# A change to a kernel

A Trainium2 kernel in raw Bass. Each change is traced through the code before it is run; then its result is given, and at the end why.

## The inputs

From the reference program:

~~~python
D_MODEL = 1024
BATCH = 1
SEQ = 256
DEPTH = 1
CHUNK = 64
Q_BLOCK = 128
N_MEM = 256
EPS = 1e-6
HG_HEADS = 4
HG_DK = 128
HG_DV = 128
HG_WIDTH = HG_HEADS * HG_DK
FOX_HEADS = 8
FOX_DH = 64
FOX_WIDTH = FOX_HEADS * FOX_DH
MEM_HEADS = 4
MEM_DH = 128
MEM_WIDTH = MEM_HEADS * MEM_DH
N_BRANCH = 3
D_FF = 2816
CONV_W = 3
IN_SPLITS = (HG_WIDTH, HG_WIDTH, HG_WIDTH, HG_WIDTH,
             FOX_WIDTH, FOX_WIDTH, FOX_WIDTH, FOX_HEADS,
             MEM_WIDTH, N_BRANCH * D_MODEL)
IN_COLS = 4 * HG_WIDTH + 3 * FOX_WIDTH + FOX_HEADS + MEM_WIDTH + N_BRANCH * D_MODEL
HEAD_DIM = 64
N_DIFF_HEADS = (D_MODEL // 2) // (2 * HEAD_DIM)
N_DIL_HEADS = (D_MODEL // 2) // HEAD_DIM
DIFF_WIDTH = N_DIFF_HEADS * 2 * HEAD_DIM
DIL_WIDTH = N_DIL_HEADS * HEAD_DIM
MIX_WIDTH = DIFF_WIDTH + DIL_WIDTH
D_FF_2 = 256 * ((8 * D_MODEL // 3 + 255) // 256)
DILATED_CONFIGS = ((128, 1), (512, 4), (2048, 16))
NUM_BUCKETS = 32
MAX_DISTANCE = 2048
_drawn_inputs = setup_inputs
def setup_inputs(seed=0):
    out = dict(first_inputs(seed))
    for name, value in second_inputs(seed + 1).items():
        if name != "x":
            out[name + "_2"] = value
    return out
def setup_inputs(seed=0):
    import zlib
    import numpy as np
    out = dict(_drawn_inputs(seed))
    spreads = {}
    factors = {'norm_mix_g': 3.459,
     'norm_mem_g': 8.0,
     'hgrn_lb_logits': 8.0,
     'hgrn_norm_g': 6.749,
     'fox_f_bias': 3.678,
     'fox_q_norm_g': 8.0,
     'fox_k_norm_g': 8.0,
     'mem_q_norm_g': 8.0,
     'mem_k_norm_g': 8.0,
     'norm_ffn_g': 11.135,
     'ffn_conv_b': 15.35,
     'ffn1_norm_2': 10.194,
     'lambda_q1_2': 200.0,
     'lambda_k2_2': 200.0,
     'ffn2_norm_2': 30.248,
     'mix_norm_2': 8.0,
     'lambda_k1_2': 64.0,
     'lambda_q2_2': 3.655,
     'subln_gain_2': 64.0,
     'rel_bias_2': 24.784}
    for name, (base, spread) in spreads.items():
        noise = np.random.default_rng([zlib.crc32(name.encode()), seed]).standard_normal(out[name].shape)
        drawn = base * np.exp(spread * noise) if base else spread * noise
        out[name] = __import__('jax').numpy.asarray(drawn.astype(out[name].dtype))
    for name, factor in factors.items():
        out[name] = (out[name] * factor).astype(out[name].dtype)
    return out
~~~

## The kernel

This version passes the check below. Parts that the changes do not touch are left out, as marked.

~~~python
import concourse.bass as bass
from concourse import mybir
from concourse.alu_op_type import AluOpType as ALU
from contextlib import ExitStack
F32 = mybir.dt.float32
F32R = mybir.dt.float32r
U8 = mybir.dt.uint8
I32 = mybir.dt.int32
ACT = mybir.ActivationFunctionType
AXX = mybir.AxisListType.X
EPS = 1e-6
ROOT = 1024 ** -0.5
# ... lines 13 to 19 stand in the diff
GAINS = ("norm_mix_g", "norm_ffn_g", "ffn1_norm_2", "mix_norm_2", "ffn2_norm_2", "norm_mem_g")
EIGHT = tuple(range(8))
MAGIC = float(0x5F3759DF)
HEADS = [("fq", 0), ("fk", 0), ("fq", 1), ("fk", 1), ("mq", 0), ("mq", 1), ("mk", 0), ("mk", 1)]
MAPS1 = [("fox", h) for h in range(8)] + [("mem", h) for h in range(4)]
MAPS2 = [("diff", h, j) for h in range(4) for j in (0, 1)] + [("dil", h) for h in range(8)]
# ... lines 26 to 29 left out
    def take(self):
        self.n += 1
        return self.banks[(self.n - 1) % len(self.banks)]
class Tiles:
    def __init__(self):
        self.at, self.full, self.free = {}, [0] * 8, [0] * 8
    def take(self, key, b, full=True):
        before = self.free[b]
        self.full[b] += full
        self.free[b] += 1
        self.at[key] = (b, self.full[b], self.free[b])
        return before
class Count:
    def __init__(self, sem):
        self.sem, self.n = sem, 0
    def next(self):
        self.n += 1
        return self.sem, 1
    def now(self):
        return self.sem, self.n
def ffn_plan(f, wa, a0, wv, v0, wd):
    seq = []
# ... lines 52 to 63 left out
def weight_plan(I):
# ... lines 65 to 75 left out
    branches = [[(("br", bi, u), block(I[name], 0, 512, 512 * u, 512)) for u in range(2)]
                for bi, name in enumerate(("w_br_hgrn", "w_br_fox", "w_br_mem"))]
    plan += branches[0][:1]
    plan += [(("mk", u), cols(I["mem_kv_w"], 256 * u)) for u in range(2)]
# ... lines 80 to 92 left out
def heads(x, n):
    return x.rearrange("p (h d) -> p h d", h=n)
def build(nc, plan, I, out):
    ctx = ExitStack()
    with ctx:
        def sb(name, n, dt=F32, parts=128):
            return ctx.enter_context(nc.sbuf_tensor(name, [parts, n], dt))
        def sem(name):
            return ctx.enter_context(nc.semaphore(name))
        NR, NS = 3, 3
        raw = [sb(f"raw{i}", 2048) for i in range(NR)]
        wh = [sb(f"wh{i}", 2048, F32R) for i in range(NS)]
        wl = [sb(f"wl{i}", 2048, F32R) for i in range(NS)]
        hTh, hTl = sb("hTh", 2048, F32R), sb("hTl", 2048, F32R)
# ... lines 107 to 113 stand in the diff
        Am, Ax = sb("Am", 1024), sb("Ax", 512)
        Iv, Sg, Vt, Vm = sb("Iv", 1024), sb("Sg", 1024), sb("Vt", 1024), sb("Vm", 1024)
# ... lines 116 to 121 stand in the diff
        bank = [ctx.enter_context(nc.psum_tensor(f"ps{i}", [128, 512], F32)) for i in range(8)]
        used = [0]
        def small(n):
            used[0] += n
            assert used[0] <= 640
            return sm[:, used[0] - n:used[0]]
        raw_in = [sem(f"raw_in{i}") for i in range(NR)]
        xt_in, w0_in = ([sem(f"{name}{p}") for p in range(4)] for name in ("xt_in", "w0_in"))
        w1_in = [sem(f"w1_in{p}") for p in range(2)]
        x_in, c_in, gt_in, vt_in, fb_in, lam_in, masks_in, mem_in, mt_in, gain_in, bias_in, out_st = (
            sem(n) for n in ("x_in", "c_in", "gt_in", "vt_in", "fb_in", "lam_in", "masks_in", "mem_in", "mt_in", "gain_in",
                             "bias_in", "out_st"))
        xt_hi, xt_lo, mt_hi, mt_lo = (sem(n) for n in ("xt_hi", "xt_lo", "mt_hi", "mt_lo"))
        w0_hi, w0_lo, w1_hi, w1_lo = (sem(n) for n in ("w0_hi", "w0_lo", "w1_hi", "w1_lo"))
        ps_full = [sem(f"ps_full{b}") for b in range(8)]
        ps_free = [sem(f"ps_free{b}") for b in range(8)]
        w_hi, w_lo, turn_hi, down_done, half_done = (sem(n) for n in ("w_hi", "w_lo", "turn_hi", "down_done", "half_done"))
        rstd_made, diag_made, ones_set = (sem(n) for n in ("rstd_made", "diag_made", "ones_set"))
# ... lines 140 to 145 stand in the diff
        dec_sub, dec_exp, dec_mul = (sem(n) for n in ("dec_sub", "dec_exp", "dec_mul"))
        ch_sub, ch_exp, ch_mul = (sem(n) for n in ("ch_sub", "ch_exp", "ch_mul"))
        ho_sq, ho_sum, ho_rs, ya_made = (sem(n) for n in ("ho_sq", "ho_sum", "ho_rs", "ya_made"))
        lg_neg, lg_abs, lg_exp, lg_one, lg_ln, lf_made = (
            sem(n) for n in ("lg_neg", "lg_abs", "lg_exp", "lg_one", "lg_ln", "lf_made"))
        fk_made, fq_made, zero_set = (sem(n) for n in ("fk_made", "fq_made", "zero_set"))
        lf_clear = sem("lf_clear")
        mem_sq, mem_rs, gate_sig = (sem(n) for n in ("mem_sq", "mem_rs", "gate_sig"))
        h_sq, h_sum, h_made = (sem(n) for n in ("h_sq", "h_sum", "h_made"))
        guard, pv_done, comb_made = sem("guard"), sem("pv_done"), sem("comb_made")
        bias_neg, bias_made = sem("bias_neg"), sem("bias_made")
        oa_sq, oa_sum, oa_done, sub_made = (sem(n) for n in ("oa_sq", "oa_sum", "oa_done", "sub_made"))
        mrg_fox, mrg_all, m_hi, m_lo = (sem(n) for n in ("mrg_fox", "mrg_all", "m_hi", "m_lo"))
        cv_in, cv_out, ff_act, ff_y, y_hi, y_lo = (sem(n) for n in ("cv_in", "cv_out", "ff_act", "ff_y", "y_hi", "y_lo"))
        fin_sq, fin_hn, fin_rs, fin_a, fin_v = (sem(n) for n in ("fin_sq", "fin_hn", "fin_rs", "fin_a", "fin_v"))
        fin_pre, fin_root = sem("fin_pre"), sem("fin_root")
        ident = C[:, C_ID:C_ID + 128]
# ... lines 163 to 167 left out
        Q, K, G, E0, E1 = (HG[:, 1024 * j:1024 * j + 1024] for j in range(5))
        E = (E0, E1)
        Qf, Kf = (Q, Iv[:, :]), (K, Vm[:, :])
        Qa, KA = (BIGT[:, 4096:5120], E1), BIGT[:, 5120:6144]
        Qb, KB = (Q, G), K
        ROW = (slice(0, 64), slice(64, 128))
        merged, times = BIGT[:, 0:2048], K[:, 0:256]
        y_b, y_c, OA, OB = Iv, Sg, Sg, Iv
        PT2 = PT + [Hn[:, 512 * j:512 * j + 512] for j in range(4)]
        lam4, lamp = Ax[:, 0:256], Ax[:, 256:384]
        final_gain = Q
# ... lines 179 to 192 left out
        def head_cols(name, u):
            if name in ("fq", "fk"):
                return slice(16 * u + 8 * (name == "fk"), 16 * u + 8 * (name == "fk") + 8)
            return slice(4 * u + 8 * (name == "mk"), 4 * u + 8 * (name == "mk") + 4)
# ... lines 197 to 200 left out
        U = {key: i for i, (key, _) in enumerate(plan)}
        NU = len(plan)
        tiles = Tiles()
        at = tiles.at
# ... lines 205 to 207 left out
        def full(key):
            return ps_full[at[key][0]], at[key][1]
        def free(key):
            return ps_free[at[key][0]], at[key][2]
        def emptied(key):
            return ps_free[at[key][0]], 1
# ... lines 214 to 223 left out
        def turned(a, i):
            return PT[i % 2] if a == 0 else PT[i // 2 % 2] if i < 8 else PT2[i % 6]
# ... lines 226 to 241 left out
        def by_token(n):
            return RB[:, :].unsqueeze(1).to_broadcast([128, n, 256])
        def pe_program(pe):
            W, T = Banks(0, 1), Banks(2, 3, 4, 5)
            WF = Banks(0, 1, 6, 7)
            def take(key, b, filled=True):
                before = tiles.take(key, b, filled)
                if before:
                    pe.wait_ge(ps_free[b], before)
                return bank[b]
            def weights(i):
                pe.wait_ge(w_lo, i + 1)
            def three(o, lw, rw, ks, first, last, ready=None):
                (lh, ll), (rh, rl) = lw, rw
                for k in ks:
                    for j, (l, r) in enumerate(((lh, rh), (lh, rl), (ll, rh))):
# ... lines 258 to 276 left out
            def rows_out(key, banks, mid=None):
# ... lines 278 to 285 left out
                ins.then_inc(ps_full[b], 1)
                unit_end[i] = full(key)
            def toks_out(key, banks, src=hT_at, ready=None, mid=None):
# ... lines 289 to 296 left out
                ins.then_inc(ps_full[b], 1)
                unit_end[i] = full(key)
            def turn(key, src, p, n, split=True):
                b = T.take()
# ... lines 301 to 303 left out
                for q in range(4):
                    k, m = 2 * p + q // 2, q % 2
                    ins = pe.transpose(t[:, q * 128:q * 128 + 128], src[:, m * n + k * 128:m * n + k * 128 + 128], ident)
                ins.then_inc(ps_full[b], 1)
# ... lines 308 to 310 left out
            def spread(k):
                b = T.take()
# ... lines 313 to 319 left out
                ins.then_inc(ps_full[b], 1)
            def norm_pair(key0, key1, k):
                keys = (key0, key1)
                bs = [[WF.take(), WF.take()] for _ in range(2)]
                for half, ks in enumerate(((4, 5, 6, 7), (0, 1, 2, 3))):
                    for j in range(2):
                        i = U[keys[j]]
                        for m in range(2):
                            b = bs[j][m]
                            t = bank[b] if half else take(keys[j] + (m,), b)
# ... lines 330 to 333 left out
                            if half:
                                ins.then_inc(ps_full[b], 1)
# ... lines 336 to 342 left out
            i, bs = U["hf", 0], [WF.take(), WF.take()]
            ts = [take(("hf", 0, m), bs[m]) for m in range(2)]
            for n in range(4):
                pe.wait_ge(*((w0_lo, n + 1) if n < 3 else (w_lo, 1)))
                for m in range(2):
                    ins = three(ts[m][:, 0:256], weight_left(i, 256, m * 128), right(hT_at), (2 * n, 2 * n + 1), n == 0,
                                n == 3, (lambda k: (xt_lo, k + 2)) if m == 0 else None)
                    if n == 3:
                        ins.then_inc(ps_full[bs[m]], 1)
# ... lines 352 to 354 left out
            for m in range(2):
                for n, ks in enumerate((EIGHT[0:4], EIGHT[4:8])):
# ... lines 357 to 359 left out
            ins.then_inc(ps_full[b], 1)
# ... lines 361 to 363 left out
            rows_out(("hq", 1), T)
# ... lines 365 to 371 left out
            ins.then_inc(ps_full[b], 1)
            unit_end[i] = full("ff")
            toks_out(("hi", 0), WF)
            b = T.take()
            t = take("fft", b)
            pe.wait_ge(*free("ff"))
            for m in range(2):
                ins = pe.transpose(t[:, m * 8:m * 8 + 8], F2[0:8, m * 128:m * 128 + 128], ident[0:8, 0:8])
# ... lines 380 to 405 stand in the diff
                pe.wait_ge(ch_mul, 8)
                for h in range(4):
                    ins = pe.matmul(t[:, h * 128:h * 128 + 128], E1[:, h * 256:h * 256 + 128],
                                    E1[:, h * 256 + 128:h * 256 + 256], start=True, stop=True)
                ins.then_inc(ps_full[b], 1)
            def hgrn_out():
# ... lines 412 to 418 stand in the diff
                    for h in range(4):
                        o = t[:, h * 128:h * 128 + 128]
                        iv = [Iv[:, j * 512 + h * 128:j * 512 + h * 128 + 128] for j in range(2)]
                        if m == 1:
                            pe.matmul(o, Ax[:, h * 128:h * 128 + 128], iv[0], start=True, stop=False)
                        ins = pe.matmul(o, Am[:, (2 * h + m) * 128:(2 * h + m) * 128 + 128], iv[m], start=m == 0, stop=True)
                    ins.then_inc(ps_full[6 + m], 1)
# ... lines 426 to 433 left out
            b = T.take()
# ... lines 435 to 438 left out
            pe.matmul(t[:, 128:256], diag[:, 128:256], tri, start=False, stop=True).then_inc(ps_full[b], 1)
            def score_operands(a, i, m, n):
                if a == 0 and i >= 8:
                    kb, q, k = i - 8, G, Am
# ... lines 443 to 451 left out
            def scores(a, i):
                b = T.take()
# ... lines 454 to 461 left out
                elif a == 0:
                    if i % 2 == 0:
                        pe.wait_ge(*free(("ht", "mq", (i - 8) // 2)))
                        pe.wait_ge(*free(("ht", "mk", (i - 8) // 2)))
# ... lines 466 to 475 left out
                ins.then_inc(ps_full[b], 1)
            def turns(a, i):
                b = T.take()
# ... lines 479 to 485 left out
                for j, (m, kb) in enumerate(blocks(a, i)):
                    o = cuts(a, i)[m][0] + kb * 128
                    ins = pe.transpose(t[:, j * 128:j * 128 + 128], src[:, o:o + 128], ident)
                ins.then_inc(ps_full[b], 1)
            def values(a, i):
                if a == 0:
# ... lines 492 to 494 left out
                    at_o = lambda m: bank[6 + m][:, h * n:h * n + n]
# ... lines 496 to 502 left out
                elif MAPS2[i][0] == "diff":
                    h = MAPS2[i][1]
                    ob = bank[OBANK["diff", h]]
# ... lines 506 to 510 left out
                else:
                    h = MAPS2[i][1]
                    g, q = h // 4, h % 4
                    ob = bank[OBANK["dil", g]]
# ... lines 515 to 520 left out
                for m in range(2):
                    js = [(j, kb) for j, (m2, kb) in enumerate(blocks(a, i)) if m2 == m]
                    for x, (j, kb) in enumerate(js):
# ... lines 524 to 536 left out
            def branch(bi, u, half, src, ready=None):
# ... lines 538 to 545 left out
                ins.then_inc(ps_full[b], 1)
# ... lines 547 to 573 left out
            toks_out(("mk", 0), W, ready=lambda k: (mt_lo, k + 2), mid=lambda: step(0, None, None, [7]))
            head_turn("mq", 0, E0)
            head_turn("mq", 1, E0)
            toks_out(("mk", 1), W)
            toks_out(("mv", 0), W, mid=lambda: head_turn("mk", 0, E1))
            step(0, 8)
            toks_out(("mv", 1), W, mid=lambda: step(0, 9, 8))
            head_turn("mk", 1, E1)
# ... lines 582 to 601 left out
            def begin_half(k, c, banks=T):
                bs = [banks.take(), banks.take()]
                return [take(("out", k, c, m), bs[m]) for m in range(2)]
            def stretch(key, t, m, ks):
                ins = three(t[:, :], left(yhT_at, m), weight_wide(U[key], key[3]), ks, ks[0] == 0, ks[-1] == 7)
                if ks[-1] == 7:
                    ins.then_inc(ps_full[at["out", key[1], key[2], m][0]], 1)
# ... lines 609 to 630 left out
            for n, ks in enumerate(((4, 5), (6, 7))):
# ... lines 632 to 636 left out
            def down_part(f, j, n, t=None, c=0, w=512):
                i, m, nh, o = U["down", f, j], n % 2, n // 2, j % 2 * 512
                fresh = t is not None or j == 0
                if t is None:
                    t = take(("acc", f, n), acc[n]) if j == 0 else bank[acc[n]]
# ... lines 642 to 648 left out
            def ffn(f, k, k_next):
# ... lines 650 to 670 left out
                for n in (2, 3, 0, 1):
                    down_part(f, 10, n).then_inc(ps_full[acc[n]], 1)
                    if n == 0:
                        T.n = 0
# ... lines 675 to 677 left out
            def last_units(f):
# ... lines 679 to 687 left out
                down_part(f, 10, 2).then_inc(ps_full[acc[2]], 1)
                down_part(f, 10, 0).then_inc(ps_full[acc[0]], 1)
                down_part(f, 9, 3)
                down_part(f, 10, 3).then_inc(ps_full[acc[3]], 1)
                down_part(f, 9, 1).then_inc(ps_full[acc[1]], 1)
                unit_end[U["down", f, 9]] = full(("acc", f, 1))
                for h in range(2):
                    b = WF.take()
                    t = take(("last", h), b)
                    down_part(f, 10, 1, t, 256 * h, 256).then_inc(ps_full[b], 1)
# ... lines 698 to 736 left out
            for n, ks in enumerate(((4, 5), (6, 7))):
# ... lines 738 to 742 left out
        def act_program(act):
            seq = Count(a_seq)
            hi_next = [0]
            def hi_to(i):
                while hi_next[0] <= min(i, NU - 1):
# ... lines 748 to 753 left out
                    act.activation(wh[j % NS][:, 0:n], raw[j % NR][:, 0:n], ACT.Copy).then_inc(w_hi, 1)
            def begin(key, ahead=2):
                hi_to(U[key] + ahead)
            def turn_hi_part(key, hi, p, scale=1.0):
                act.wait_ge(*full(key))
                act.activation(hi[:, p * 512:p * 512 + 512], bank[at[key][0]][:, :], ACT.Copy,
                               scale=scale).then_inc(turn_hi, 1)
            def turn_hi_gained(key, p, g):
                act.wait_ge(*full(key))
                for j in range(2):
                    c = p * 512 + j * 256
                    act.activation(hTh[:, c:c + 256], bank[at[key][0]][:, j * 256:j * 256 + 256], ACT.Copy,
# ... lines 766 to 775 left out
            def toks_scaled(dst, key, rs, n=256):
                act.wait_ge(*full(key))
                t = bank[at[key][0]]
                act.activation(dst[:, 0, :], t[:, 0:n], ACT.Copy, scale=rs[:, 0:1]).then_inc(*seq.next())
                act.activation(dst[:, 1, :], t[:, n:2 * n], ACT.Copy, scale=rs[:, 1:2]).then_inc(*emptied(key))
            def gained_hi(p, g, made):
                for k in (2 * p, 2 * p + 1):
                    c = slice(k * 256, k * 256 + 256)
                    act.activation(hTh[:, c], XT[:, c], ACT.Copy, scale=gain_col(g, k)).then_inc(made, 1)
# ... lines 785 to 795 left out
            act.activation(lams, ones[:, 0:2], ACT.Copy).then_inc(*seq.next())
            act.wait_ge(gt_in, 16)
            for p in range(4):
                act.wait_ge(xt_in[p], 16)
                gained_hi(p, 0, xt_hi)
                c = slice(p * 512, p * 512 + 512)
                act.wait_ge(w0_in[p], 16)
                act.activation(wh[0][:, c], raw[0][:, c], ACT.Copy).then_inc(*((w0_hi, 1) if p < 3 else (w_hi, 1)))
            for p in range(2):
                c = slice(p * 1024, p * 1024 + 1024)
                act.wait_ge(w1_in[p], 16)
                act.activation(wh[1][:, c], raw[1][:, c], ACT.Copy).then_inc(*((w_hi, 1) if p else (w1_hi, 1)))
# ... lines 808 to 817 left out
            for u in range(2):
                begin(("hq", u))
                act.wait_ge(*free(("hq", u)))
                act.activation(E1[:, u * 512:u * 512 + 512], Q[:, u * 512:u * 512 + 512], ACT.Sigmoid).then_inc(q_sig, 1)
# ... lines 822 to 844 left out
            def level(n):
                act.wait_ge(dec_sub, 2 * n + 2)
                act.activation(E[n % 2], E[n % 2], ACT.Exp).then_inc(dec_exp, 1)
# ... lines 848 to 860 left out
            level(0)
            for u in range(12):
                begin(("gate", u))
                if u in (5, 6):
                    mem_squares(u - 5)
# ... lines 866 to 871 stand in the diff
                    act.wait_ge(ch_sub, 4)
                    act.activation(E1, E1, ACT.Exp).then_inc(ch_exp, 1)
                elif u == 9:
                    act.wait_ge(*full("ax"))
                    act.wait_ge(lam_made, 1)
                    act.activation(Ax[:, :], bank[at["ax"][0]][:, :], ACT.Copy).then_inc(*emptied("ax"))
                elif u == 10:
                    for m in range(2):
                        act.wait_ge(*full(("ho", m)))
                        act.activation(P[m][:, :], bank[6 + m][:, :], ACT.Square).then_inc(ho_sq, 1)
# ... lines 882 to 892 left out
            def exps(a, i):
# ... lines 894 to 900 left out
                t = bank[at[key][0]]
                for m in range(2):
                    x, z = cuts(a, i)[m]
                    c = slice(2 * i + m, 2 * i + m + 1)
                    act.activation(P[i % 2][:, x:z], t[:, x:z], ACT.Exp, bias=mn[:, c], scale=-1.0,
                                   accum_out=den[:, c]).then_inc(*(emptied(key) if m else seq.next()))
            sq_a, sq_b = Ax[:, :], Am[:, 0:512]
# ... lines 908 to 914 left out
            for j in range(2):
                r = ROW[1 - j]
                act.activation(Kf[j].rearrange("p (k n) -> p k n", k=4)[r], F2[r, :].unsqueeze(1).to_broadcast([64, 4, 256]),
# ... lines 918 to 945 left out
            begin(("mk", 0))
            act.wait_ge(mem_rs, 1)
            act.wait_ge(*full(("ht", "fk", 1)))
            head_norm("mk", 0, mrs, E1, sq_a)
            begin(("mk", 1))
            head_norm("mk", 1, mrs, E1, sq_a)
# ... lines 952 to 967 left out
            def merged_hi(p):
# ... lines 969 to 971 left out
                act.activation(h, merged[:, p * 512:p * 512 + 512], ACT.Copy).then_inc(m_hi, 1)
# ... lines 973 to 991 left out
            def toeplitz():
# ... lines 993 to 995 left out
                act.dma_start(times, I["times"]).then_inc(bias_in, 16)
            def ffn(f, k, yT_free, k_next):
                for j in range(11):
                    n = 11 * f + j
                    keys = (("up", f, j, 0), ("up", f, j, 1))
                    c, g = P[j % 2], PT[j % 2]
# ... lines 1002 to 1008 left out
                    if f == 0:
# ... lines 1010 to 1014 left out
                        if 2 <= j < 6:
                            act.wait_ge(bias_in, 32)
                            piece = BIGT[:, j * 1024 - 2048:j * 1024 - 1024]
                            act.activation(piece, piece, ACT.Copy, scale=-1.0).then_inc(bias_neg, 1)
# ... lines 1019 to 1027 left out
                    act.activation(yTh[:, j % 2 * 512:j % 2 * 512 + 512], g[:, :], ACT.Copy).then_inc(y_hi, 1)
# ... lines 1029 to 1098 left out
            def last_scaled(m, nh):
                h = Hn[:, m * 1024 + nh * 512:m * 1024 + nh * 512 + 512]
                act.activation(h, h, ACT.Copy, scale=fin[m][1]).then_inc(fin_a, 1)
# ... lines 1102 to 1117 left out
        def dve_program(dve):
# ... lines 1119 to 1128 left out
            def lo_half(j, part):
                c = slice(part * 1024, part * 1024 + 1024)
# ... lines 1131 to 1138 left out
            def turn_lo_part(key, hi, lo, p, scale=None):
                h, l, t = hi[:, p * 512:p * 512 + 512], lo[:, p * 512:p * 512 + 512], bank[at[key][0]]
# ... lines 1141 to 1146 left out
                ins.then_inc(*emptied(key))
            def turn_lo_gained(key, p, g):
                dve.wait_ge(turn_hi, turn_no[key])
                for j in range(2):
                    c = slice(p * 512 + j * 256, p * 512 + j * 256 + 256)
                    dve.scalar_tensor_tensor(out=hTl[:, c], in0=bank[at[key][0]][:, j * 256:j * 256 + 256],
                                             scalar=gain_col(g, 2 * p + j), in1=hTh[:, c].bitcast(F32), op0=ALU.mult,
                                             op1=ALU.subtract).then_inc(*(emptied(key) if j else seq.next()))
# ... lines 1155 to 1168 left out
            def norm_end(k):
# ... lines 1170 to 1173 left out
                for m in range(2):
                    dve.tensor_scalar(diag[:, m * 128:m * 128 + 128], ident, y[:, m:m + 1], None,
                                      ALU.mult).then_inc(diag_made, 1)
            def spread_out(k):
                dve.wait_ge(*full(("rb", k)))
                dve.tensor_copy(RB[:, :], bank[at["rb", k][0]][:, 0:256]).then_inc(*emptied(("rb", k)))
# ... lines 1180 to 1187 left out
            def pair_scaled(dst, key, scale=None):
                dve.wait_ge(*full(key + (1,)))
                for m in range(2):
                    o, i = dst[:, m * 256:m * 256 + 256], bank[at[key + (m,)][0]][:, 0:256]
# ... lines 1192 to 1195 left out
                    ins.then_inc(*emptied(key + (m,)))
            def rows_scaled(dst, key, scale=None):
                o, i = v3(dst), v3(bank[at[key][0]][:, :])
# ... lines 1199 to 1203 left out
                ins.then_inc(*emptied(key))
            def query_rows(dst, u, key, ms=(None,)):
                for m in ms:
                    k2 = key if m is None else key + (m,)
                    t = bank[at[k2][0]]
                    dve.wait_ge(*full(key if m is None else key + (1,)))
                    for j in range(2):
# ... lines 1211 to 1215 left out
                        dve.scalar_tensor_tensor(out=o, in0=i, scalar=-0.125, in1=w, op0=ALU.mult,
                                                 op1=ALU.mult).then_inc(*(emptied(k2) if j else seq.next()))
            def gained_lo(p, g, hi_made, made):
                for k in (2 * p, 2 * p + 1):
                    c = slice(k * 256, k * 256 + 256)
# ... lines 1221 to 1223 left out
            for p in range(4):
                gained_lo(p, 0, xt_hi, xt_lo)
                c = slice(p * 512, p * 512 + 512)
# ... lines 1227 to 1229 left out
            for p in range(2):
                c = slice(p * 1024, p * 1024 + 1024)
# ... lines 1232 to 1242 left out
            for u in range(2):
                begin(("hq", u))
                s = Q[:, u * 512:u * 512 + 512]
# ... lines 1246 to 1255 left out
            dve.tensor_copy(F2[0:8, 0:256], bank[at["ff"][0]][0:8, 0:256]).then_inc(*emptied("ff"))
# ... lines 1257 to 1281 left out
            dve.wait_ge(*seq.now())
            dve.tensor_scalar(E0, E0, 2.0 ** -63, None, ALU.max).then_inc(f_made, 1)
            dve.wait_ge(f_made, 1)
            dve.tensor_scalar(K, E0, -1.0, 1.0, ALU.mult, ALU.add).then_inc(k_made, 1)
            def level_sub(n):
                half = HALVES[n]
# ... lines 1288 to 1294 stand in the diff
                else:
                    dve.tensor_copy(v[:, :, 1, :], g[:, :, 1, :]).then_inc(dec_sub, 1)
            def level_mul(n):
                v, kv, qv = (x.rearrange("p (a c b) -> p a c b", c=2, b=HALVES[n]) for x in (E[n % 2], K, Q))
# ... lines 1299 to 1322 stand in the diff
            dve.memset(E0, 1.0).then_inc(*seq.next())
            dve.wait_ge(*seq.now())
            dve.memset(E0.rearrange("p (c n) -> p c n", n=64)[:, :, 0:1], 0.0).then_inc(*seq.next())
            dve.wait_ge(*seq.now())
            dve.tensor_tensor_scan(G, E0, E1, 0.0, ALU.mult, ALU.add).then_inc(*seq.next())
            dve.wait_ge(*seq.now())
# ... lines 1329 to 1340 stand in the diff
                                  ALU.subtract).then_inc(ch_sub, 1)
                dve.tensor_copy(e4[:, :, 2, :], g4[:, :, 2, :]).then_inc(ch_sub, 1)
                dve.tensor_tensor(e4[:, :, 3, :], g4[:, :, 3, :], last[2].to_broadcast([128, 4, 64]),
                                  ALU.add).then_inc(ch_sub, 1)
            def chunk_mul():
                dve.wait_ge(ch_exp, 1)
                for h in range(4):
                    a, z = slice(h * 256, h * 256 + 128), slice(h * 256 + 128, h * 256 + 256)
                    dve.tensor_tensor(E1[:, a], E1[:, a], K[:, a], ALU.mult).then_inc(ch_mul, 1)
                    dve.tensor_tensor(E1[:, z], E1[:, z], Q[:, z], ALU.mult).then_inc(ch_mul, 1)
            def hgrn_sums():
                for m in range(2):
                    dve.wait_ge(ho_sq, m + 1)
                    dve.tensor_reduce(hoss[:, 4 * m:4 * m + 4], heads(P[m][:, :], 4), AXX, ALU.add).then_inc(ho_sum, 1)
            def hgrn_scaled():
                dve.wait_ge(ho_rs, 1)
                dve.wait_ge(g_made, 2)
                for m in range(2):
                    s = Sg[:, m * 512:m * 512 + 512]
                    dve.tensor_tensor(heads(P[m][:, :], 4), heads(bank[6 + m][:, :], 4),
                                      hoy[:, 4 * m:4 * m + 4].unsqueeze(2).to_broadcast([128, 4, 128]),
                                      ALU.mult).then_inc(*emptied(("ho", m)))
                    dve.wait_ge(*free(("ho", m)))
                    dve.tensor_tensor(s, s, P[m][:, :], ALU.mult).then_inc(ya_made, 1)
            for u in range(12):
# ... lines 1366 to 1376 stand in the diff
                    level_mul(u)
                elif u == 7:
                    level_out(6)
                elif u == 8:
                    chunk_sub()
# ... lines 1382 to 1389 left out
            dve.tensor_copy(F2[:, :], bank[at["fcum"][0]][:, 0:256]).then_inc(*emptied("fcum"))
# ... lines 1391 to 1395 left out
            def head_out(name, u, dst, gain_col, scale):
                key = ("ht", name, u)
                dve.wait_ge(*full(key))
                dve.tensor_scalar(dst[:, u * 512:u * 512 + 512], bank[at[key][0]][:, :], gain_col, scale, ALU.mult,
                                  ALU.mult).then_inc(*emptied(key))
            def fox_out(name, u, dst, scale):
                key = ("ht", name, u)
                dve.wait_ge(*full(key))
                for j in range(2):
                    r = ROW[j]
                    dve.tensor_scalar(dst[j][r, u * 512:u * 512 + 512], bank[at[key][0]][r, :], col(name)[r], scale,
                                      ALU.mult, ALU.mult).then_inc(*(emptied(key) if j else seq.next()))
# ... lines 1408 to 1411 left out
            def heads_done(dst, rec, dd, n, kind, i):
# ... lines 1413 to 1416 left out
                for m in range(2):
                    dve.tensor_tensor(heads(dst[:, m * 512:m * 512 + 512], n), heads(bank[6 + m][:, :], n),
                                      rec.rearrange("p (h m) -> p h m", m=2)[:, :, m:m + 1].to_broadcast([128, n, 512 // n]),
                                      ALU.mult).then_inc(*emptied((kind, m)))
# ... lines 1421 to 1432 left out
            def diff_out(h):
                ob = bank[OBANK["diff", h]]
                dve.wait_ge(pv_done, values_at(1, 2 * h))
                for m in range(2):
                    dve.tensor_scalar(OA[:, m * 512 + h * 128:m * 512 + h * 128 + 128], ob[:, m * 128:m * 128 + 128],
                                      rA[:, 4 * h + m:4 * h + m + 1], -1.0, ALU.mult, ALU.mult).then_inc(
                                          *(emptied(("do", h)) if m else seq.next()))
            def dil_out(g, i):
                r, ob = rdB[:, 8 * g:8 * g + 8], bank[OBANK["dil", g]]
# ... lines 1442 to 1445 left out
                for m in range(2):
                    dve.tensor_tensor(heads(OB[:, m * 512 + g * 256:m * 512 + g * 256 + 256], 4),
                                      heads(ob[:, m * 256:m * 256 + 256], 4),
                                      r.rearrange("p (h m) -> p h m", m=2)[:, :, m:m + 1].to_broadcast([128, 4, 64]),
                                      ALU.mult).then_inc(*(emptied(("bo", g)) if m else seq.next()))
            def guards(a, i):
# ... lines 1452 to 1454 left out
                for m in range(2):
                    x, z = cuts(a, i)[m]
                    s, lo = bank[at[key][0]][:, x:z], mn[:, 2 * i + m:2 * i + m + 1]
# ... lines 1458 to 1463 left out
            def copies(a, i):
# ... lines 1465 to 1472 left out
                dve.tensor_copy(turned(a, i)[:, 0:n], bank[at[key][0]][:, 0:n]).then_inc(*emptied(key))
# ... lines 1474 to 1483 left out
            def gated(bi, u, half):
# ... lines 1485 to 1489 left out
                dve.tensor_tensor(g, bank[at[key][0]][:, :], g, ALU.mult).then_inc(*emptied(key))
# ... lines 1491 to 1494 left out
            sq_a, sq_b = Ax[:, :], Am[:, 0:512]
# ... lines 1496 to 1542 left out
            begin(("mk", 0))
            head_out("mq", 0, G, col("mq"), -(128.0 ** -0.5))
            head_out("mq", 1, G, col("mq"), -(128.0 ** -0.5))
            head_sum("mk", 0, sq_a, mss, 128)
            begin(("mk", 1))
            head_sum("mk", 1, sq_a, mss, 128)
            head_out("mk", 0, Am, col("mk"), 1.0)
# ... lines 1550 to 1554 left out
            head_out("mk", 1, Am, col("mk"), 1.0)
# ... lines 1556 to 1589 left out
            def project(k):
                def x_half(c):
                    for m in range(2):
                        xs, key = X[:, m * 1024 + c * 512:m * 1024 + c * 512 + 512], ("out", k, c, m)
                        dve.wait_ge(*full(key))
                        dve.tensor_tensor(xs, xs, bank[at[key][0]][:, :], ALU.add).then_inc(*emptied(key))
# ... lines 1596 to 1603 left out
            def x_part(f, n, scale):
# ... lines 1605 to 1607 left out
                dve.scalar_tensor_tensor(out=xs, in0=bank[at["acc", f, n][0]][:, :], scalar=scale, in1=xs, op0=ALU.mult,
                                         op1=ALU.add).then_inc(*emptied(("acc", f, n)))
            def ffn(f, k, scale, k_next):
                for j in range(11):
                    n = 11 * f + j
                    ka, kv = ("up", f, j, 0), ("up", f, j, 1)
                    c, g = P[j % 2], PT[j % 2]
                    gv = g if j else PT[1]
# ... lines 1616 to 1644 left out
                    if f == 0 and 6 <= j < 8:
                        dve.wait_ge(bias_neg, 4)
                        piece = heads(BIGT[:, j * 1024 - 4096:j * 1024 - 3072], 4)
                        dve.tensor_tensor(piece, piece, times.unsqueeze(1).to_broadcast([128, 4, 256]),
# ... lines 1649 to 1702 left out
            rows_scaled(K[:, 0:512], ("kb", 0))
# ... lines 1704 to 1717 left out
            rows_scaled(K[:, 512:1024], ("kb", 1))
# ... lines 1719 to 1739 left out
            def gained(n):
                m, nh = n % 2, n // 2
                c = slice(m * 1024 + nh * 512, m * 1024 + nh * 512 + 512)
# ... lines 1743 to 1775 left out
            for h in range(2):
                x, key = xs[:, 256 * h:256 * h + 256], ("last", h)
                dve.wait_ge(*full(key))
                dve.scalar_tensor_tensor(out=x, in0=bank[at[key][0]][:, 0:256], scalar=0.5, in1=x, op0=ALU.mult,
                                         op1=ALU.add).then_inc(*emptied(key))
# ... lines 1781 to 1787 left out
        def pool_program(pool):
            seq = Count(p_seq)
            def rstd(ss, y, width, made=None):
# ... lines 1791 to 1795 left out
                for r in range(3):
                    pool.wait_ge(*seq.now())
                    pool.tensor_tensor(t, y, y, ALU.mult).then_inc(*seq.next())
                    pool.wait_ge(*seq.now())
                    pool.tensor_tensor(t, t, a, ALU.mult).then_inc(*seq.next())
                    pool.wait_ge(*seq.now())
                    pool.tensor_scalar(t, t, -0.5, 1.5, ALU.mult, ALU.add).then_inc(*seq.next())
# ... lines 1803 to 1808 stand in the diff
                                   lam4[:, 128 * j + 64:128 * j + 128], ALU.mult).then_inc(lam_mul, 1)
            pool.wait_ge(lam_exp, 1)
            pool.tensor_tensor(lam, lams[:, 0:1], lams[:, 1:2], ALU.subtract).then_inc(*seq.next())
            pool.wait_ge(*seq.now())
            pool.tensor_scalar(lam, lam, 0.8 - 0.6, None, ALU.add).then_inc(lam_made, 1)
# ... lines 1814 to 1818 left out
            pool.tensor_tensor(v3(ffx), v3(ffx), fb.unsqueeze(1).to_broadcast([128, 2, 8]), ALU.add).then_inc(*seq.next())
# ... lines 1820 to 1839 left out
            def head_scaled(name, u, src, y, n):
                v = v3(src)[:, :, u * 256:u * 256 + 256].rearrange("p t (h d) -> p t h d", d=n)
                w = y[:, head_cols(name, u)].rearrange("p (t h) -> p t h", t=2).unsqueeze(3).to_broadcast(
# ... lines 1843 to 1851 left out
            for u in range(2):
                head_rstd(mss[:, 8 + 4 * u:12 + 4 * u], my[:, 8 + 4 * u:12 + 4 * u], 128, ("mk", u))
                head_scaled("mk", u, E1, my, 128)
# ... lines 1855 to 1861 left out
            for n, q in enumerate((Qa[0], Qb[0], Qa[1], Qb[1])):
# ... lines 1863 to 1870 left out
            pool.tensor_tensor(va, va, oay.unsqueeze(2).to_broadcast([128, 8, 128]), ALU.mult).then_inc(oa_done, 1)
        def sp_program(sp):
# ... lines 1873 to 1876 left out
            for p in range(4):
                c = slice(p * 512, p * 512 + 512)
                sp.dma_start(XT[:, c], I["x_turned"][:, c]).then_inc(xt_in[p], 16)
                sp.dma_start(raw[0][:, c], I["units"][0, :, c]).then_inc(w0_in[p], 16)
            for p in range(2):
                c = slice(p * 1024, p * 1024 + 1024)
# ... lines 1883 to 1890 left out
            sp.dma_start(masks[:, :], I["masks"]).then_inc(masks_in, 16)
# ... lines 1892 to 1897 left out
            for n, nh in enumerate((1, 0)):
# ... lines 1899 to 1910 left out
def constants():
    import numpy as np
    p = np.arange(128)
    c = np.zeros((128, 544), np.float32)
    c[:, C_ID:C_ID + 128] = np.eye(128)
    c[:, C_TRI:C_TRI + 128] = p[:, None] <= p[None, :]
    c[:, C_CM + 128:C_CM + 256] = np.where(p[None, :] <= p[:, None], 0.0, BIG)
    for h in range(8):
        c[h, C_FS + h] = 1.0
        c[8 + h, C_FS + 8 + h] = 1.0
# ... lines 1921 to 1936 stand in the diff
    c, masks, row, times, log_times = constants()
    weights = weight_plan(I)
    plan = [(key, w.shape[0] // 128 * w.shape[1]) for key, w in weights]
    units = np.zeros((len(plan), 128, 2048), np.float32)
    for i, (_, w) in enumerate(weights):
        units[i, :, 0:plan[i][1]] = w.reshape(-1, 128, w.shape[1]).transpose(1, 0, 2).reshape(128, -1)
    def turned(x):
        return x.T.reshape(-1, 128, x.shape[0]).transpose(1, 0, 2).reshape(128, -1)
    def as_columns(v):
        return np.reshape(v, (-1, 128)).T
    columns = np.zeros((128, NROWS), np.float32)
# ... lines 1948 to 1950 left out
    for name, g in (("fq", "fox_q_norm_g"), ("fk", "fox_k_norm_g"), ("mq", "mem_q_norm_g"), ("mk", "mem_k_norm_g"),
                    ("hg", "hgrn_norm_g"), ("sub", "subln_gain_2")):
        columns[:, ROWS[name]] = np.resize(I[g][0], 128)
    bias = np.zeros((128, 16, 256), np.float32)
    for n in range(16):
        seen = row >= 0 if n < 8 else (row >= 0) & (times > 0)
        bias[:, n, :] = np.where(seen, I["rel_bias_2"][np.maximum(row, 0), n], np.float32(-BIG))
    lambdas = np.concatenate([I[g][0] for g in ("lambda_q1_2", "lambda_k1_2", "lambda_q2_2", "lambda_k2_2")])
    arrays = {"x": I["x"], "mem": I["mem"], "final": I["final_norm_2"], "units": units, "x_turned": turned(I["x"][0]),
              "mem_turned": turned(I["mem"][0]), "gains": np.concatenate([as_columns(I[g][0]) for g in GAINS], 1),
              "columns": columns, "bias": bias.reshape(128, 4096), "times": log_times,
              "lambdas": np.tile(lambdas, (128, 1)), "forget_bias": np.tile(I["fox_f_bias"][0], (128, 1)),
              "const": c, "masks": masks}
    return plan, {name: np.ascontiguousarray(a) for name, a in arrays.items()}
def kernel(**inputs):
# ... lines 1966 to 1974 left out
    out = nc.dram_tensor("out_0", (1, 256, 1024), _mybir.dt.float32, kind="ExternalOutput").ap()
# ... lines 1976 to 1978 left out
~~~

## The check

Each version is built for the chip and then run in the instruction-level simulator with its race detector on. The run must end, and the outputs must be finite and agree with the reference within bounds. A version can fail by a data race, a semaphore race, a deadlock, NaN or inf, wrong values, a read of memory that it has not written, or a refusal by the build. The simulator fills memory that was never written with NaN and refuses most reads of bytes that still belong to an earlier tile. The race detector takes semaphore waits and drains, with what follows from them, as order. Queue order serves between TensorE's matmuls and transposes, except in the row-tile case below; on another engine it does not order a compute instruction's write after an earlier compute instruction's read, whatever the distance. It also counts as data races, when nothing orders them, two engines on one PSUM bank and 32-partition quadrant, reads included; two matmuls from different row tiles of one tiling mode into one bank and quadrant; and two Pool instructions in which different Q7 cores both read or both write the same 16 partitions, the cores being counted from each operand's start partition. A wait on an engine's compute instruction covers its earlier compute instructions. Most reads of SBUF or PSUM bytes last written under another tensor's name are refused, padding included.

## Change 1, to the kernel above

~~~diff
--- before.py
+++ after.py
@@ -13,7 +13,8 @@
 BIG = 1e30
 FF = 2816
 HALVES = (1, 2, 4, 8, 16, 32, 64)
-PAIRS = [[(0, a, 128 - a)] for a in HALVES[:5]] + [[(0, 32, 32), (64, 32, 32)], [(0, 64, 64)]]
+LEVELS = [[(b, 32, a, 32 - a) for b in range(0, 128, 32)] for a in HALVES[:5]] + [
+    [(b, 32, 32, 32) for b in (0, 64)], [(0, 64, 64, 64)]]
 C_ID, C_TRI, C_CM, C_FS = 0, 128, 256, 512
 ROWS = {"cw": 0, "cb": 66, "lb": 88, "fq": 96, "fk": 97, "mq": 98, "mk": 99, "hg": 100, "sub": 101}
 NROWS = 102
@@ -107,7 +108,7 @@
         X, Hn = sb("X", 2048), sb("Hn", 2048)
         XT, GT = sb("XT", 2048), sb("GT", 48)
         C = sb("C", 544)
-        masks = sb("masks", 7 * 128, U8)
+        masks = sb("masks", 6 * 32, U8)
         VT = sb("VT", NROWS)
         BIGT = sb("BIGT", 6144)
         HG = sb("HG", 5 * 1024)
@@ -116,6 +117,7 @@
         yTh, yTl = sb("yTh", 1024, F32R), sb("yTl", 1024, F32R)
         P = [sb(f"P{i}", 512) for i in range(2)]
         PT = [sb(f"PT{i}", 512) for i in range(2)]
+        Near = PT[0][:, 0:256]
         sm = sb("sm", 640)
         RB, diag, ones = sb("RB", 256), sb("diag", 256), sb("ones", 128)
         F2 = sb("F2", 256)
@@ -140,6 +142,7 @@
         sq_made = sem("sq_made")
         a_seq, v_seq, p_seq = sem("a_seq"), sem("v_seq"), sem("p_seq")
         f_sig, q_sig, q_made, g_sig, g_made = (sem(n) for n in ("f_sig", "q_sig", "q_made", "g_sig", "g_made"))
+        am_clear, near_placed = sem("am_clear"), sem("near_placed")
         lb_sub, lb_exp = sem("lb_sub"), sem("lb_exp")
         lam_mul, lam_sum, lam_exp, lam_made = (sem(n) for n in ("lam_mul", "lam_sum", "lam_exp", "lam_made"))
         f_made, k_made, f_ln = (sem(n) for n in ("f_made", "k_made", "f_ln"))
@@ -380,26 +383,25 @@
             ins.then_inc(ps_full[b], 1)
             toks_out(("hi", 1), WF)
             def own_products():
-                bs = [T.take(), T.take()]
+                b = T.take()
                 pe.wait_ge(k_made, 1)
                 pe.wait_ge(q_made, 2)
-                for j, b in enumerate(bs):
-                    t = take(("kq", j), b)
-                    for q in range(4):
-                        c = slice((4 * j + q) * 128, (4 * j + q) * 128 + 128)
-                        ins = pe.matmul(t[:, q * 128:q * 128 + 128], K[:, c], Q[:, c], start=True, stop=True)
-                    ins.then_inc(ps_full[b], 1)
+                t = take("kq", b)
+                for q in range(8):
+                    for x in range(0, 128, 32):
+                        c = slice(q * 128 + x, q * 128 + x + 32)
+                        ins = pe.matmul(t[x:x + 32, q * 32:q * 32 + 32], K[:, c], Q[:, c], start=True, stop=True)
+                ins.then_inc(ps_full[b], 1)
             def level_products(n):
                 pe.wait_ge(dec_mul, 2 * n + 2)
-                for j in range(2):
-                    b = T.take()
-                    t = take(("lv", n, j), b)
-                    for q in range(4):
-                        s = E[n % 2][:, (4 * j + q) * 128:(4 * j + q) * 128 + 128]
-                        for x, a, z in PAIRS[n]:
-                            ins = pe.matmul(t[x:x + z, q * 128 + x + a:q * 128 + x + a + z], s[:, x:x + z],
-                                            s[:, x + a:x + a + z], start=True, stop=True)
-                    ins.then_inc(ps_full[b], 1)
+                b = T.take()
+                t = take(("lv", n), b)
+                for q in range(8):
+                    s = E[n % 2][:, q * 128:q * 128 + 128]
+                    for x, w, a, z in LEVELS[n]:
+                        ins = pe.matmul(t[x:x + w, q * w + w - z:q * w + w], s[:, x:x + w], s[:, x + a:x + a + z],
+                                        start=True, stop=True)
+                ins.then_inc(ps_full[b], 1)
             def cross_products():
                 b = T.take()
                 t = take("ax", b)
@@ -412,7 +414,8 @@
                 for m in range(2):
                     t = take(("ho", m), 6 + m)
                     if m == 0:
-                        pe.wait_ge(*free(("lv", 6, 1)))
+                        pe.wait_ge(*free(("lv", 6)))
+                        pe.wait_ge(near_placed, 4)
                         pe.wait_ge(*free(("hi", 1)))
                     else:
                         pe.wait_ge(*free("ax"))
@@ -866,6 +869,10 @@
                 if 1 <= u <= 6:
                     level(u)
                 elif u == 7:
+                    act.wait_ge(*free(("lv", 4)))
+                    for x in range(0, 128, 32):
+                        act.activation(heads(Am[x:x + 32, :], 8)[:, :, x:x + 32], heads(Near[x:x + 32, :], 8),
+                                       ACT.Copy).then_inc(near_placed, 1)
                     for j in range(4):
                         gate_sigmoid(j)
                 elif u == 8:
@@ -1288,7 +1295,7 @@
                 v, g = (x.rearrange("p (a c b) -> p a c b", c=2, b=half) for x in (E[n % 2], G))
                 end = g[:, :, 0, half - 1:half].to_broadcast([128, 512 // half, half])
                 if n >= 2:
-                    dve.wait_ge(*full(("lv", n - 2, 1)))
+                    dve.wait_ge(*full(("lv", n - 2)))
                 dve.tensor_tensor(v[:, :, 0, :], end, g[:, :, 0, :], ALU.subtract).then_inc(dec_sub, 1)
                 if half < 64:
                     dve.tensor_tensor(v[:, :, 1, :], g[:, :, 1, :], end, ALU.subtract).then_inc(dec_sub, 1)
@@ -1299,24 +1306,22 @@
                 dve.wait_ge(dec_exp, n + 1)
                 dve.tensor_tensor(v[:, :, 0, :], v[:, :, 0, :], kv[:, :, 0, :], ALU.mult).then_inc(dec_mul, 1)
                 dve.tensor_tensor(v[:, :, 1, :], v[:, :, 1, :], qv[:, :, 1, :], ALU.mult).then_inc(dec_mul, 1)
+            def near_out(key, n, a):
+                mk = masks[:, n * 32 + a:n * 32 + 32].unsqueeze(1).to_broadcast([128, 8, 32 - a])
+                dve.wait_ge(*full(key))
+                dve.copy_predicated(heads(Near, 8)[:, :, a:32], mk,
+                                    heads(bank[at[key][0]][:, 0:256], 8)[:, :, a:32]).then_inc(*emptied(key))
             def level_out(n):
-                for j in range(2):
-                    key = ("lv", n, j)
-                    dve.wait_ge(*full(key))
-                    if n == 0:
-                        dve.wait_ge(*free(("kq", j)))
-                    else:
-                        dve.wait_ge(*free(("lv", n - 1, j)))
-                    for x, a, z in PAIRS[n]:
-                        c = slice(x + a, x + a + z)
-                        to, fro = (heads(y, 4)[:, :, c] for y in (Am[x:x + z, j * 512:j * 512 + 512],
-                                                                  bank[at[key][0]][x:x + z, :]))
-                        if n < 5:
-                            mk = masks[0:z, n * 128 + a:n * 128 + 128].unsqueeze(1).to_broadcast([z, 4, z])
-                            ins = dve.copy_predicated(to, mk, fro)
-                        else:
-                            ins = dve.tensor_copy(to, fro)
-                        ins.then_inc(*(emptied(key) if x == PAIRS[n][-1][0] else seq.next()))
+                key = ("lv", n)
+                if n < 5:
+                    dve.wait_ge(*free(("lv", n - 1) if n else "kq"))
+                    near_out(key, n + 1, HALVES[n])
+                    return
+                dve.wait_ge(*full(key))
+                for x, w, a, z in LEVELS[n]:
+                    dve.tensor_copy(heads(Am[x:x + w, :], 8)[:, :, x + a:x + a + z],
+                                    heads(bank[at[key][0]][x:x + w, 0:8 * w], 8)).then_inc(
+                                        *(emptied(key) if x == LEVELS[n][-1][0] else seq.next()))
             lo_to(U["hi", 1] + 2)
             dve.wait_ge(f_ln, 1)
             dve.wait_ge(k_made, 1)
@@ -1329,12 +1334,13 @@
             level_sub(0)
             level_mul(0)
             dve.wait_ge(masks_in, 16)
+            dve.wait_ge(am_clear, 2)
             def chunk_sub():
                 g4, e4 = (x.rearrange("p (h c b) -> p h c b", h=4, b=64) for x in (G, E1))
                 last = [g4[:, :, c, 63:64] for c in range(4)]
                 dve.tensor_tensor(c01.unsqueeze(2), last[0], last[1], ALU.add).then_inc(*seq.next())
                 dve.wait_ge(*seq.now())
-                dve.wait_ge(*full(("lv", 5, 1)))
+                dve.wait_ge(*full(("lv", 5)))
                 dve.tensor_tensor(e4[:, :, 0, :], c01.unsqueeze(2).to_broadcast([128, 4, 64]), g4[:, :, 0, :],
                                   ALU.subtract).then_inc(ch_sub, 1)
                 dve.tensor_tensor(e4[:, :, 1, :], last[1].to_broadcast([128, 4, 64]), g4[:, :, 1, :],
@@ -1366,11 +1372,7 @@
                 lo_to(U["gate", u] + (1 if u else 2))
                 rows_scaled(BIGT[:, u * 512:u * 512 + 512], ("gate", u))
                 if u == 0:
-                    for j in range(2):
-                        key = ("kq", j)
-                        dve.wait_ge(*full(key))
-                        dve.tensor_tensor(heads(Am[:, j * 512:j * 512 + 512], 4), heads(bank[at[key][0]][:, :], 4),
-                                          ident.unsqueeze(1).to_broadcast([128, 4, 128]), ALU.mult).then_inc(*emptied(key))
+                    near_out("kq", 0, 0)
                 elif u < 7:
                     level_sub(u)
                     level_out(u - 1)
@@ -1803,6 +1805,8 @@
                     pool.wait_ge(*seq.now())
                     pool.tensor_tensor(y, y, t, ALU.mult).then_inc(*(made if made and r == 2 else seq.next()))
             pool.memset(ones[:, :], 1.0).then_inc(ones_set, 1)
+            pool.memset(Near, 0.0).then_inc(am_clear, 1)
+            pool.memset(Am[:, :], 0.0).then_inc(am_clear, 1)
             pool.wait_ge(lam_in, 16)
             for j in range(2):
                 pool.tensor_tensor(lamp[:, 64 * j:64 * j + 64], lam4[:, 128 * j:128 * j + 64],
@@ -1921,16 +1925,17 @@
     c[8:16, C_FS + 16] = 1.0
     c[0:8, C_FS + 17] = -1.0
     c[64:80, C_FS:] = c[0:16, C_FS:]
-    m = np.zeros((128, 7, 128), np.float32)
-    for n, b in enumerate(HALVES):
-        s, t = p[:, None], p[None, :]
-        m[:, n, :] = (s // (2 * b) == t // (2 * b)) & (s // b % 2 == 0) & (t // b % 2 == 1)
+    m = np.zeros((128, 6, 32), np.float32)
+    s, t = p[:, None] % 32, p[None, :32]
+    m[:, 0, :] = s == t
+    for n, b in enumerate(HALVES[:5]):
+        m[:, n + 1, :] = (s // (2 * b) == t // (2 * b)) & (s // b % 2 == 0) & (t // b % 2 == 1)
     d = 128 + p[:, None] - np.arange(256)[None, :]
     far = np.minimum(31, 16 + (np.log(np.maximum(d, 1) / 16) / np.log(128.0) * 16).astype(np.int64))
     row = np.where(d < 0, -1, np.where(d < 16, d, far))
     times = (d <= 128) * 1 + (d % 4 == 0) + (d % 16 == 0)
     log_times = np.where((d < 0) | (times == 0), 0.0, np.log(np.maximum(times, 1)))
-    return c, m.reshape(128, 896).astype(np.uint8), row, times, log_times.astype(np.float32)
+    return c, m.reshape(128, 192).astype(np.uint8), row, times, log_times.astype(np.float32)
 def laid_out(inputs):
     import numpy as np
     I = {name: np.asarray(a) for name, a in inputs.items()}
~~~

### Trace

1. Hunks in order.
 - `PAIRS` becomes `LEVELS`, tuples (x, w, a, z).
 - `masks` shrinks from 896 to 192 byte columns.
 - `Near` names `PT[0][:, 0:256]`.
 - Semaphores `am_clear` and `near_placed` are added.
 - `own_products` and `level_products` take one `T` bank each instead of two, with 32-column packing (64 at n=6).
 - `hgrn_out` waits `free(("lv", 6))` and `near_placed` 4.
 - ACT copies `Near` into `Am` at u == 7.
 - `level_sub` and `chunk_sub` wait on renamed keys.
 - `near_out` is new and `level_out` is rewritten.
 - DVE waits `am_clear` 2. The kq multiply by `ident` becomes `near_out("kq", 0, 0)`.
 - Pool clears `Near` and `Am`.
 - The host masks become [128, 6, 32].

2. `LEVELS` by hand.
 - n=0: (0,32,1,31), (32,32,1,31), (64,...), (96,...).
 - n=4: a=16, z=16.
 - n=5: (0,32,32,32) and (64,32,32,32).
 - n=6: (0,64,64,64).
 The output is `t[x:x + w, q * w + w - z:q * w + w]`. For n=0, q=0 that is columns 1:32, with left s[:, 0:32] and right s[:, 1:32], so N=31. For n=4, q=7 it is columns 240:256 against s[:, x+16:x+32]. For n=6, q=7 it is columns 448:512 with right s[:, 64:128]. Shapes agree, and 512 fp32 is exactly one bank.

3. Are these matmuls legal tiles? The left operand spans 128 partitions in every case, so all share one row tile. Outputs start at 0, 32, 64 or 96 with 32 rows, or at 0 with 64 rows. The Trainium skill (TensorE) lists 0/32/64/96 as output start partitions for column tiles. Start 96 with M=32 is new among these products, and no printed line refuses it. The rule about different row tiles in one bank does not apply.

4. Does repeated `start=True` in one bank spoil data? The skill's PSUM page says first_mm clears bits over bank × quadrant, not data. Every product is a single start/stop matmul and none accumulates. In quadrant 0, q=1 clears the bits of q=0, whose values stay.

5. Bank accounting. `kq` has one `take`, one `ps_full` increment after the last matmul, and one `emptied` in `near_out`. Each `("lv", n)` has one take and one full increment. For n<5 its one emptying is in `near_out`; for n=5 it is on x==64 only, x==0 using `seq.next()`; for n=6 it is on x==0. Counts balance. `T` advances 1+7=8 where it advanced 2+14=16; both are 0 modulo 4. Each take of a bank taken before waits `ps_free[b]` anyway.

6. Masks and values. `near_out("kq", 0, 0)` uses mask columns 0:32, which hold s == t. `level_out(0)` calls `near_out(key, 1, 1)`: mask 33:64, bank columns 1..31 of each 32. `level_out(4)` uses mask 176:192 and columns 16..31. These are exactly the columns the matmul wrote, so no unwritten PSUM is read. In the host array m[:, n+1, :] takes s modulo 32, and the later token t has its b bit set, so t ≥ b and the cut at a loses nothing.

7. Does the whole causal triangle reach `Am`? `Near` holds the diagonal and levels 1 to 16 inside each 32 block. Level 5 fills rows 0:32 × 32:64 and rows 64:96 × 96:128. Level 6 fills rows 0:64 × 64:128. The rest must be zero, and `pool.memset(Am[:, :], 0.0)` supplies that where the ident multiply did before. Per head q the ACT copy writes `Am[x:x+32, q*128+x : +32]`, the correct place.

8. Who writes `Near` first, and is the partial overwrite ordered? Pool clears it, then `Am`, each incrementing `am_clear`. DVE waits for 2 before the unit loop, so both are complete. `near_out` on kq empties kq; `level_out(0)` waits `free("kq")`; `level_out(n)` waits `free(("lv", n - 1))`. Every write of `Near` after the first therefore follows a semaphore wait on the last. The one `return` for n<5 skips nothing needed by n≥5, whose destinations are disjoint from one another and from `Near`.

9. ACT at u == 7 waits `free(("lv", 4))`, signalled by DVE at u=5. DVE reaches u=5 with `level_sub(5)`, which waits only lv 3. This adds no cycle, since DVE's u=5 needs no ACT work from u=7. That wait covers all DVE writes of `Near` and, through `am_clear`, the Pool clear of `Am`. Could ACT's four copies race with DVE's `level_out(5)` or `level_out(6)`? Rows 0:32 get ACT columns 0:32, DVE columns 32:64 and 64:128; rows 32:64 get ACT 32:64, DVE 64:128; rows 64:96 get ACT 64:96, DVE 96:128. These are disjoint bytes in SBUF, where banks do not matter.

10. Reader side. `hgrn_out` waits `free(("lv", 6))`, covering all DVE writes, and `near_placed` 4, which four increments on one engine meet only when all are done. m=1 follows on the same queue.

11. E buffers. `level_sub(n)` waits `full(("lv", n - 2))`; the increment is on the last matmul, and the skill says matmuls complete in order, so all eight heads are read. `chunk_sub` rewrites E1, last read by level 5, and waits `full(("lv", 5))`.

12. Is `PT[0]` otherwise busy between the clear and the u == 7 copy? Printed users are attention `copies` through `turned` and the ffn, both later. DVE's later write follows a PE tile issued after PE waited `near_placed`, if fox turns follow `hgrn_out` as the definitions suggest. `mem_squares` and early scratch uses of `PT[0]` or `Am` are on left-out lines, so that part stays open.

13. Operand legality. `masks` stays uint8 as before, the PSUM source is fp32, and ACT copies start at 0, 32, 64, 96 with 32 partitions. Pool touches only SBUF. Both memsets cover all partitions from 0, so each core keeps its own. SBUF shrinks, and two semaphores are a small growth.

14. Forecast: no printed line yields a fault. The riskiest new access is ACT reading `Near` and writing `Am` beside DVE and PE; `act.wait_ge(*free(("lv", 4)))` and `pe.wait_ge(near_placed, 4)` close it. The remainder is hidden scratch use of `PT[0]` or `Am` and the output start at partition 96. A pass is expected.

Verdict before the run: it passes the check (chance of passing: 72 in 100).

### Result

The version passed the check. It also gave the right result on a Trainium2 chip.

## Why change 1 passed

A near version read memory that it had not written, or went out of bounds:

~~~text
RuntimeError: Attempt to read data for psum tensor ps4 (id: 5) accessed memory that's partially uninitialized
~~~

From that version to this one (the hunks that bear on the fault; one other is left out):

~~~diff
--- before.py
+++ after.py
@@ -14,5 +14,5 @@
 FF = 2816
 HALVES = (1, 2, 4, 8, 16, 32, 64)
-LEVELS = [[(b, a, 32 - a, 32) for b in range(0, 128, 32)] for a in HALVES[:5]] + [
+LEVELS = [[(b, 32, a, 32 - a) for b in range(0, 128, 32)] for a in HALVES[:5]] + [
     [(b, 32, 32, 32) for b in (0, 64)], [(0, 64, 64, 64)]]
 C_ID, C_TRI, C_CM, C_FS = 0, 128, 256, 512
@@ -399,6 +399,6 @@
                 for q in range(8):
                     s = E[n % 2][:, q * 128:q * 128 + 128]
-                    for x, a, z, w in LEVELS[n]:
-                        ins = pe.matmul(t[x:x + z, q * w + w - z:q * w + w], s[:, x:x + z], s[:, x + a:x + a + z],
+                    for x, w, a, z in LEVELS[n]:
+                        ins = pe.matmul(t[x:x + w, q * w + w - z:q * w + w], s[:, x:x + w], s[:, x + a:x + a + z],
                                         start=True, stop=True)
                 ins.then_inc(ps_full[b], 1)
@@ -1307,18 +1307,19 @@
                 dve.tensor_tensor(v[:, :, 0, :], v[:, :, 0, :], kv[:, :, 0, :], ALU.mult).then_inc(dec_mul, 1)
                 dve.tensor_tensor(v[:, :, 1, :], v[:, :, 1, :], qv[:, :, 1, :], ALU.mult).then_inc(dec_mul, 1)
-            def near_out(key, n):
+            def near_out(key, n, a):
+                mk = masks[:, n * 32 + a:n * 32 + 32].unsqueeze(1).to_broadcast([128, 8, 32 - a])
                 dve.wait_ge(*full(key))
-                dve.copy_predicated(heads(Near, 8), masks[:, n * 32:n * 32 + 32].unsqueeze(1).to_broadcast([128, 8, 32]),
-                                    heads(bank[at[key][0]][:, 0:256], 8)).then_inc(*emptied(key))
+                dve.copy_predicated(heads(Near, 8)[:, :, a:32], mk,
+                                    heads(bank[at[key][0]][:, 0:256], 8)[:, :, a:32]).then_inc(*emptied(key))
             def level_out(n):
                 key = ("lv", n)
                 if n < 5:
                     dve.wait_ge(*free(("lv", n - 1) if n else "kq"))
-                    near_out(key, n + 1)
+                    near_out(key, n + 1, HALVES[n])
                     return
                 dve.wait_ge(*full(key))
-                for x, a, z, w in LEVELS[n]:
-                    dve.tensor_copy(heads(Am[x:x + z, :], 8)[:, :, x + a:x + a + z],
-                                    heads(bank[at[key][0]][x:x + z, 0:8 * w], 8)).then_inc(
+                for x, w, a, z in LEVELS[n]:
+                    dve.tensor_copy(heads(Am[x:x + w, :], 8)[:, :, x + a:x + a + z],
+                                    heads(bank[at[key][0]][x:x + w, 0:8 * w], 8)).then_inc(
                                         *(emptied(key) if x == LEVELS[n][-1][0] else seq.next()))
             lo_to(U["hi", 1] + 2)
~~~

The easiest place to break was the match between what `level_products` writes in PSUM and what `near_out` reads. The matmul fills only the last z of each w columns: 31 of 32 at level 0, 16 of 32 at level 4. `for x, w, a, z in LEVELS[n]` with left `s[:, x:x + w]` writes all 32 rows of each block, and `heads(bank[at[key][0]][:, 0:256], 8)[:, :, a:32]` reads exactly columns a to 31. The mask is cut the same way.

The near version had `(b, a, 32 - a, 32)` and wrote `t[x:x + z, ...]`, so 31 rows at level 0 and 16 at level 4, with the first a columns also unwritten. It then read all 128 rows and all 256 columns. A predicate does not limit what is read, as the message on `ps4` shows: "partially uninitialized". The tile belonged to one of levels 0 to 4: kq writes every 32 by 32 block in full, and the copies of levels 5 and 6 read just what their matmuls write. Every element that the masks of levels 0 to 4 select was written even in the near version, so only the unselected ones can have raised the message. The deciding rule comes from the check and its message.

The rest of `Am`, zeros included, holds through `pool.memset(Am[:, :], 0.0)`, the wait on `am_clear` 2, and the waits on `free(("lv", 4))` and `near_placed` 4.

The trace in hindsight. The forecast was right. Step 6 decided it: the columns read, 1 to 31 at level 0 and 16 to 31 at level 4, are those written. The full 32 rows, which the near version also lacked, follow from the ranges in step 2.

Step 11 says "all eight heads are read"; HG_HEADS is 4, and q runs over eight blocks, four heads times two token halves. Step 7's "Per head q" has the same slip. Neither changes an order or a byte range.

Step 12 rested on left-out lines and on a guess that the fox turns follow `hgrn_out`. The pass settles, for the check, its doubt about scratch use of `PT[0]` and `Am`, and the build's acceptance of output start 96; the chip run gave the right result too.

To carry over. When a predicated copy replaces a full one over matmul output in PSUM, compare the rows and columns the matmuls write with every element the copy reads, whatever the mask; here the copy's slice and the left operand's width both had to match.
